# A change to a kernel

A Trainium2 kernel in Tile. Each change is traced through the code before it is run; then its result is given, and at the end why.

## The inputs

From the reference program:

~~~python
D_MODEL = 1024
BATCH = 1
SEQ = 2048
DEPTH = 1
CHUNK = 64
QBLK = 128
MIX_WIDTH = D_MODEL
DIFF_QK_DIM = 64
DIFF_V_DIM = 2 * DIFF_QK_DIM
DIFF_HEADS = (MIX_WIDTH // 2) // DIFF_V_DIM
SB_DIM = 64
SB_HEADS = (MIX_WIDTH // 2) // SB_DIM
NUM_BUCKETS = 32
MAX_DISTANCE = 128
D_FF = ((8 * D_MODEL + 3 * 256 - 1) // (3 * 256)) * 256
EPS = 1e-6
DIFF_Q_COLS = DIFF_HEADS * 2 * DIFF_QK_DIM
DIFF_V_COLS = DIFF_HEADS * DIFF_V_DIM
SB_COLS = SB_HEADS * SB_DIM
IN_COLS = 2 * DIFF_Q_COLS + DIFF_V_COLS + 3 * SB_COLS
SPLIT_POINTS = (DIFF_Q_COLS, 2 * DIFF_Q_COLS, 2 * DIFF_Q_COLS + DIFF_V_COLS,
                2 * DIFF_Q_COLS + DIFF_V_COLS + SB_COLS,
                2 * DIFF_Q_COLS + DIFF_V_COLS + 2 * SB_COLS)
kernel_name = "hymba_diffattn_stickbreaking_block"
_drawn_inputs = setup_inputs
def setup_inputs(seed: int = 0) -> dict:
    key = jax.random.key(seed)
    ks = jax.random.split(key, 20)
    f32 = jnp.float32
    def gain(k, shape):
        return 1.0 + 0.05 * jax.random.normal(k, shape, f32)
    return {
        "x": jax.random.normal(ks[0], (BATCH, SEQ, D_MODEL), f32),
        "norm1_w": gain(ks[1], (DEPTH, D_MODEL)),
        "w_in": jax.random.normal(ks[2], (DEPTH, D_MODEL, IN_COLS), f32) * D_MODEL ** -0.5,
        "q_norm_w": gain(ks[3], (DEPTH, DIFF_QK_DIM)),
        "k_norm_w": gain(ks[4], (DEPTH, DIFF_QK_DIM)),
        "lambda_q1": 0.1 * jax.random.normal(ks[5], (DEPTH, DIFF_QK_DIM), f32),
        "lambda_k1": 0.1 * jax.random.normal(ks[6], (DEPTH, DIFF_QK_DIM), f32),
        "lambda_q2": 0.1 * jax.random.normal(ks[7], (DEPTH, DIFF_QK_DIM), f32),
        "lambda_k2": 0.1 * jax.random.normal(ks[8], (DEPTH, DIFF_QK_DIM), f32),
        "diff_out_norm_w": gain(ks[9], (DEPTH, DIFF_V_DIM)),
        "sb_out_norm_w": gain(ks[10], (DEPTH, SB_DIM)),
        "w_out": jax.random.normal(ks[11], (DEPTH, MIX_WIDTH, D_MODEL), f32) * MIX_WIDTH ** -0.5,
        "norm2_w": gain(ks[12], (DEPTH, D_MODEL)),
        "w_gate": jax.random.normal(ks[13], (DEPTH, D_MODEL, D_FF), f32) * D_MODEL ** -0.5,
        "w_up": jax.random.normal(ks[14], (DEPTH, D_MODEL, D_FF), f32) * D_MODEL ** -0.5,
        "w_down": jax.random.normal(ks[15], (DEPTH, D_FF, D_MODEL), f32) * D_FF ** -0.5,
        "rel_bias": 0.5 * jax.random.normal(ks[16], (NUM_BUCKETS, DIFF_HEADS), f32),
    }
def setup_inputs(seed=0):
    import zlib
    import numpy as np
    out = dict(_drawn_inputs(seed))
    spreads = {}
    factors = {'lambda_q1': 8.0, 'lambda_k2': 3.289}
    for name, (base, spread) in spreads.items():
        noise = np.random.default_rng([zlib.crc32(name.encode()), seed]).standard_normal(out[name].shape)
        drawn = base * np.exp(spread * noise) if base else spread * noise
        out[name] = __import__('jax').numpy.asarray(drawn.astype(out[name].dtype))
    for name, factor in factors.items():
        out[name] = (out[name] * factor).astype(out[name].dtype)
    return out
~~~

## The kernel

This version passes the check below. Parts that the changes do not touch are left out, as marked.

~~~python
# ... lines 1 to 5 stand in the diff
import concourse.tile as tile
from concourse import mybir
from concourse.masks import make_identity
F32 = mybir.dt.float32
F16 = mybir.dt.float16
BF16 = mybir.dt.bfloat16
I32 = mybir.dt.int32
# ... lines 13 to 15 left out
PSUM = bass.MemoryType.PSUM
DRAM = bass.MemoryType.DRAM
S, D, P = 2048, 1024, 128
NT, KT, NC = S // P, D // P, S // 512
FF = 2816
NFG = FF // 256
EPS = 1e-6
LAM0 = 0.8 - 0.6 * math.exp(0.0)
# ... lines 24 to 29 stand in the diff
WT = (4, 7, 10)
LAG0, LAG, PF, CD, CS, LO = 0, 8, 8, 1.0, 1.0, 0.5
KW = {"A": 1.0, "D": 1.0, "P": 1.0}
AHEAD = 2
AHN = 0
QB, KB, ZB, AB, SB, PD = 4, 7, 9, 6, 3, 5
XL = (0, 4, 5, 1, 2, 6, 3)
CU = 3
WE = "AP"
LE, SE, AE = "DP", "D", "P"
def rel_onehot():
    rel = np.arange(383) - 255
    n = np.abs(rel)
    with np.errstate(divide="ignore"):
        nf = np.maximum(n, 1).astype(np.float32)
        large = 8 + (np.log(nf / np.float32(8)) / np.float32(math.log(16.0)) * np.float32(8)).astype(np.int32)
    large = np.minimum(large, 15)
    b = (rel > 0).astype(np.int32) * 16 + np.where(n < 8, n, large)
    oh = np.zeros((32, 384), np.float32)
# ... lines 49 to 61 stand in the diff
        load = {"A": 0.0, "D": 0.0, "P": 0.0}
        def note(e, ns):
            load[e] += ns * KW[e]
        def pick(**cost):
            e = min(cost, key=lambda k: load[k] + cost[k] * KW[k])
# ... lines 67 to 71 left out
        def to16(dst, src, n, engines="ADP", psum=False):
            cost = {"A": 0.84 * n + 110, "D": (1.05 if psum else 0.53) * n + 70, "P": 1.1 * n + 80}
            e = pick(**{k: cost[k] for k in engines})
            if e == "A":
                ACT.copy(dst, src)
            elif e == "D":
                DVE.tensor_copy(dst, src)
            else:
                POOL.tensor_scalar(dst, src, 1.0, 0.0, op0=ALU.mult, op1=ALU.add)
        def tt(dst, a_, b_, op, n, engines="DP"):
            cost = {"D": 1.15 * n + 70, "P": 2.45 * n + 80}
            e = pick(**{k: cost[k] for k in engines})
            (DVE if e == "D" else POOL).tensor_tensor(dst, a_, b_, op)
        def pri(k):
# ... lines 86 to 92 stand in the diff
        def nm(s):
            uid[0] += 1
            return f"{s}{uid[0]}"
        def c1(n=1, name="c"):
            t = cp.tile([P, n], F32, name=nm(name))
# ... lines 98 to 103 stand in the diff
            DVE.tensor_scalar(o[:], a_[:], b_[:], c, op0=ALU.mult, **({} if c is None else {"op1": ALU.mult}))
        def pow2(m, r, p):
            DVE.tensor_scalar(m, m, 1.0e-18, None, op0=ALU.max)
            DVE.tensor_scalar(r.bitcast(I32), m.bitcast(I32), EXPM, EXPM, op0=ALU.bitwise_and, op1=ALU.bitwise_xor)
            DVE.tensor_scalar(p.bitcast(I32), m.bitcast(I32), EXPM, None, op0=ALU.bitwise_and)
        def gain_row(src, n, name, pool=None):
            t = (pool or cp).tile([P, n], F32, name=name, bufs=1)
            ACT.dma_start(t[:], src.partition_broadcast(P))
            return t
        def absmax(dst, src):
            DVE.tensor_reduce(dst, src, op=ALU.max, axis=AX.X, apply_absolute_value=True)
        def rstd(dst, ss, mul, eps):
            n = dst.shape[-1]
            if n > 1:
                ACT.activation(dst, ss, AF.Identity, bias=eps, scale=mul)
            else:
                DVE.tensor_scalar(dst, ss, mul, eps, op0=ALU.mult, op1=ALU.add)
            POOL.tensor_tensor(dst, dst, mhalf[:, :n], ALU.pow)
        def norm_gain(src, w):
            if src is not None:
                SP.dma_start(w, src.partition_broadcast(P))
            m, r, p, r4 = c1(), c1(), c1(), c1()
            absmax(m[:], w)
            pow2(m[:], r[:], p[:])
# ... lines 128 to 138 stand in the diff
            DVE.tensor_scalar(r.bitcast(I32), p.bitcast(I32), EXPM, None, op0=ALU.bitwise_xor)
        def across(dst, pt, cols, where=None):
            k = len(cols)
            with where or nullcontext():
                for j, c in enumerate(cols):
                    PE.matmul(pt[:, P * j : P * j + P], lhsT=c.to_broadcast([P, P]), rhs=id32[:], start=True, stop=True)
            DVE.tensor_reduce(dst, pt[:, : P * k], op=ALU.max, axis=AX.X)
        def scale_begin(pieces, junk=None):
            m0 = sm.tile([P, 4], F32, tag="m0", name=nm("m0"))
            for j, pc in enumerate(pieces):
# ... lines 149 to 169 left out
        def split_weight(hi, lo, st, n, sW, engines="P"):
# ... lines 171 to 185 left out
        def x_ops(xn, xt, half, j, bufs, engines="ADP", tte="DP"):
            def put(o, src):
# ... lines 188 to 192 left out
                SP.dma_start(xcd[half][o : o + k, :, j, :].rearrange("o p n -> p o n"), x16[:, : 1024 * k].rearrange("p (o n) -> p o n", o=k))
            put(0, xn[0])
            yield
# ... lines 196 to 199 left out
            yield
            put(2, xn[1])
            yield
# ... lines 203 to 216 stand in the diff
            dif = s16p.tile([P, P], F16, name="dif", bufs=1)
            DVE.tensor_scalar(dif[:], id32[:], -1.0, None, op0=ALU.mult)
            DVE.tensor_tensor(dif[:, 1:], id32[:, : P - 1], id32[:, 1:], ALU.subtract)
            edge = s16p.tile([P, P], F16, name="edge", bufs=1)
            DVE.memset(edge[:], 0.0)
            DVE.tensor_copy(edge[:, 0:1], id32[:, P - 1 : P])
            diag = s16p.tile([P, 512], F16, name="diag", bufs=1)
            DVE.memset(diag[:], 0.0)
            DVE.tensor_scalar(diag[:, 512 - P :], id32[:], CUM, None, op0=ALU.mult)
            def z4():
                return zp.tile([P, 1028], F32, tag="z4", bufs=ZB, name=nm("z4"))
            def fetch_w(g):
                st = pp.tile([P, KT, 384], F32, tag="wst", bufs=1, name=nm("wst"))
                c0 = (0 if g < 4 else 1536) + 128 * (g % 4)
                for j in range(3):
                    src = a["w_in"][0, :, c0 + 512 * j : c0 + 512 * j + 128].rearrange("(k p) n -> p k n", p=P)
# ... lines 233 to 241 left out
            r_1, p_1, _ = norm_gain(None, w1[:, :D])
            @pri("lw")
            def load_w(g, st=None):
                first = st is not None
# ... lines 246 to 256 left out
                for k in range(0, KT, kn):
                    ks = slice(k, k + kn)
# ... lines 259 to 278 left out
            def proj_tile(G, xt):
# ... lines 280 to 282 left out
                for kt in range(KT):
                    for xi, wi in ((0, 0), (0, 1), (1, 0)):
                        last = PE.matmul(pj[:, :384], lhsT=xv[:, xi, kt, :], rhs=G["w"][:, wi, kt, :], start=n == 0, stop=n == 23)
# ... lines 286 to 290 left out
            def proj_turned(G, xt, pq, pv, r):
                xv = xt[:].rearrange("p (s k n) -> p s k n", s=2, k=KT)
                for c in range(3):
                    n = 0
                    for kt in range(KT):
                        for xi, wi in ((0, 0), (0, 1), (1, 0)):
                            w_, x_ = G["w"][:, wi, kt, 128 * c : 128 * c + 128], xv[:, xi, kt, :]
                            o = pv[:, P * r : P * r + P] if c == 2 else pq[:, 256 * c + P * r : 256 * c + P * r + P]
                            last = PE.matmul(o, lhsT=x_ if c == 2 else w_, rhs=w_ if c == 2 else x_, start=n == 0, stop=n == 23)
# ... lines 300 to 303 left out
            def turned_out(G, pq, pv, qT, kT, v, j, t):
# ... lines 305 to 315 left out
                for m in range(2):
                    h, o = slice(64 * m, 64 * m + 64), slice(64 - 64 * m, 128 - 64 * m)
                    SP.dma_start(kT[o, m].rearrange("p t n -> p (t n)"), yk[0][h].rearrange("p t n -> p (t n)"))
                    for c in (0, 2):
                        SP.dma_start(qT[o, 2 - c + m].rearrange("p t n -> p (t n)"), qT[h, c + m].rearrange("p t n -> p (t n)"))
            def raw_v(G, t):
                r = t % 8
                return G["r"][t // 8].bitcast(F16)[:, 256 * r : 256 * r + 256].rearrange("p (h s e) -> p h s e", h=2, s=2)
            def raw_out(G, src, k, t):
                r = (t + 1 - k) % 8
                rv = G["r"][t // 8].bitcast(F16)[:, 256 * r : 256 * (r + k)].rearrange("p (t h s e) -> p t h s e", t=k, h=2, s=2)
                split_psum(rv[:, :, :, 0, :], rv[:, :, :, 1, :], src.rearrange("p (t h e) -> p t h e", t=k, h=2), P * k)
            @pri("po")
            def steps_out(G, t, after=None):
# ... lines 330 to 336 stand in the diff
                            PE.matmul(d[:, u - t + 1], lhsT=edge[:], rhs=raw_v(G, u - 1)[:, :, s, :], start=False, stop=False, skip_group_check=True)
                    PE.matmul(d, lhsT=dif[:], rhs=rv[:, :, :, 1, :], start=False, stop=True, skip_group_check=True)
                vv = G["v"][t // 4][:, t % 4 - 1 : t % 4 + 1, :].rearrange("p t (h s e) -> p t h s e", h=2, s=2)
                split_psum(vv[:, :, :, 0, :], vv[:, :, :, 1, :], d, 256, 1.0)
            def split_psum(hi, lo, src, n, sc=2.0 ** -11):
                if pick(A=0.84 * n + 60, D=1.05 * n + 70) == "A":
                    ACT.mul(hi, src, sc)
                else:
                    DVE.tensor_scalar(hi, src, sc, None, op0=ALU.mult)
# ... lines 346 to 348 left out
            def proj_out(g, G, pj, B, t):
                st, v, raw = B
# ... lines 351 to 365 left out
            def proj_batch(g, G, B):
                st, v, raw = B
                qT, kT = new_qk()
                if g < 4:
# ... lines 370 to 382 left out
                    for o in range(2):
                        src = rq[:, :, 2 * o : 2 * o + 2, :]
                        d = st[:, 2 * o : 2 * o + 2].rearrange("p c t s e -> p t c s e")
                        to16(d[:, :, :, 0, :], src, 512)
                        tt(d[:, :, :, 1, :], src, d[:, :, :, 0, :], ALU.subtract, 512)
                for T, c in ((qT[:, 2:4], 0), (kT[:], 2)):
                    SP.dma_start_transpose(T.rearrange("p c t n -> p (c t) n"), st[:, c : c + 2].rearrange("p c t s e -> p (c t s e)"))
                for o in (0, 64):
# ... lines 391 to 398 stand in the diff
                    else:
                        xt = pp.tile([P, 2 * D], F16, tag="xt", bufs=3, name=nm("xt"))
                        SP.dma_start(xt[:], xs[t])
                    if t % 4 == 0:
                        v = sp.tile([P, 4, 256], F16, tag="v", bufs=KB, name=nm("v"))
                        G["v"].append(v)
                    if g >= 4 and t % 8 == 0:
                        G["r"].append(bias[:].rearrange("p h n -> p (h n)") if (g, t) in ((5, 0), (6, 8)) else pp.tile([P, 4, 256], F32, tag="raw", name=nm("vr"))[:].rearrange("p t n -> p (t n)"))
                    if turned(g):
                        if t % 4 == 0:
                            qT, kT = new_qk()
                            G["q"].append(qT)
                            G["k"].append(kT)
                        if t % 2 == 0:
                            pq, pv_ = (psj.tile([P, 512], F32, tag="pj", name=nm("pj")) for _ in range(2))
                        end = proj_turned(G, xt, pq, pv_, t % 2)
                        if t % 2 == 0 and t:
                            steps_out(G, t - 1, end)
                        if t % 2 == 1:
                            turned_out(G, pq, pv_, qT, kT, v, t % 4, t)
                        if t == NT - 1:
                            steps_out(G, t)
                        yield
                        continue
                    if t % 4 == 0:
                        st = pp.tile([P, 4, 4, 2, 64], F16, tag="st", name=nm("st"))
                        raw = pp.tile([P, 4, 256], F32, tag="raw", name=nm("raw")) if g < 4 else None
                    pj, end = proj_tile(G, xt)
                    if g >= 4 and t % 2 == 0 and t:
                        steps_out(G, t - 1, end)
                    proj_out(g, G, pj, (st, v, raw), t)
                    if g >= 4 and t == NT - 1:
                        steps_out(G, t)
                    if t % 4 == 3:
                        proj_batch(g, G, (st, v, raw))
                    yield
            @pri("spl")
            def split_t(src, n, he="ADP", le="DP", wide=None, g=0):
# ... lines 437 to 442 left out
                if wide is not None and g < NG - 2 and wide % 4 == 3:
                    aT = pp.tile([P, 4, 4, 2, 64], F16, tag="st", name=nm("aT"))[:].rearrange("p c t s e -> p (c t) (s e)")
                else:
                    aT = sp.tile([P, 16, P], F16, tag="aT", bufs=AB, name=nm("aT"))
# ... lines 447 to 449 left out
            def finish(g, G, i, k, yp, ssum=None):
# ... lines 451 to 480 left out
                note("D", 350 * k + 200)
                SP.dma_start(ms[i - k + 1 : i + 1, :, g, :].rearrange("i p n -> p i n"), mo[:, :k].rearrange("p i s n -> p i (s n)"))
            def fq(g, i):
                k = 2 if g == NG - 1 else 4
                return (i % k, k)
            @pri("sc")
            def score_chunk(G, sc, i, q, m, w):
                terms = ((2 + m, m), (m, m))
                for o, (a_, b_) in enumerate(terms):
# ... lines 490 to 500 stand in the diff
                def probs(i):
                    L = (i + 1) * 128
                    near = max(0, i - 1) * 128
                    nb = i // 8 + 1
                    zs = [[], []]
                    if i % 4 == 0:
                        sums[0] = sm.tile([P, 4, 2], F32, tag="sums", bufs=3, name=nm("sums"))
                    su = sums[0][:, i % 4, :]
                    mx = sm.tile([P, 2, 8], F32, tag="mx", name=nm("mx"))
                    for m in range(2):
                        nx = 0
                        for b in range(nb):
                            n = min(1024, L - 1024 * b)
                            z = z4()
                            for c in range((n + 511) // 512):
                                lo, hi = 512 * c, min(512 * c + 512, n)
# ... lines 517 to 551 left out
                def values(i, aTs, ssum):
                    r, k = fq(g, i)
                    if r == 0:
                        ypd[0] = ps.tile([P, 512], F32, tag="yp", name=nm("yp"))
                    yp = ypd[0]
# ... lines 557 to 560 left out
                held = []
# ... lines 562 to 570 left out
            def sb_attn(g, G):
                last = {}
                front = []
# ... lines 574 to 576 left out
                def stage_a(i, m, b):
# ... lines 578 to 582 left out
                    for c in range((n - 1) // 512, -1, -1):
                        lo, hi = 512 * c, min(512 * c + 512, n)
# ... lines 585 to 598 left out
                        carry = om[:, lo : lo + 1]
                        note("A", 0.85 * w + 250)
                        note("D", 2.1 * w + 150)
                    if i == 0:
                        DVE.memset(om[:, n : n + 1], 0.0)
                        DVE.tensor_tensor(be[:, :n], be[:, :n], om[:, 1 : n + 1], ALU.mult)
                        om = be
                    wide[0] += 1
# ... lines 607 to 613 stand in the diff
                    if i // k not in ypd:
                        ypd[i // k] = ps.tile([P, 512], F32, tag="yp", name=nm("yp"))
                    yp = ypd[i // k]
                    y0 = P * r + 64 * m
                    pv(G, yp, y0, aT, b, n, 128 * m, 64, r == 0 and m == 0 and b == i // 8, False, None if i else G["r"][0].bitcast(F16)[:, :256])
                    if b == 0 and i > 0:
                        for s in range(2):
                            PE.matmul(yp[:, y0 : y0 + 64], lhsT=idc[:], rhs=raw_v(G, i)[:, m, s, :], start=False, stop=r == k - 1 and m == 1 and s == 1, skip_group_check=True)
# ... lines 622 to 625 left out
                done = 0
                for i in range(NT):
                    if i % 4 == 0:
                        level()
                    for b in range(i // 8, -1, -1):
                        for m in range(2):
                            n, aT = stage_a(i, m, b)
# ... lines 633 to 645 left out
            def fresh(t):
# ... lines 647 to 669 left out
            def build_bias():
                oh, rb = z4(), z4()
                POOL.dma_start(oh[0:32, 0:384], a["onehot"])
                POOL.dma_start(rb[0:32, 0:4], a["rel_bias"])
                rbb = rb[0:32, 512:1024].rearrange("p (h n) -> p h n", h=4)
                DVE.tensor_copy(rbb, rb[0:32, 0:4].unsqueeze(2).to_broadcast([32, 4, P]))
                for h in range(4):
                    pt = ps.tile([P, 512], F32, tag="yp", name=nm("bt"))
# ... lines 678 to 687 stand in the diff
            ahead, nq, nx = [], [], [0, 0]
            feed(0)
            Gs = {0: load_w(0, st0)}
# ... lines 691 to 710 left out
            ml, rl, pl = c1(), c1(), c1()
# ... lines 712 to 725 left out
            absmax(mm0[:], mgain[:])
            mpt = psj.tile([P, 512], F32, tag="pj", name=nm("msc"))
            across(mm1[:], mpt, [mm0[:]])
# ... lines 729 to 737 stand in the diff
                            if t == WT[2]:
                                rp2.extend(norm_gain(a["norm2_w"], w2))
                            load_wo(WT.index(t))
# ... lines 741 to 747 stand in the diff
                    next(stream)
                    emitted[0] += 1
                if emitted[0] == NG * NT and len(wos) < 4:
                    for _ in stream:
# ... lines 752 to 754 left out
            def load_wo(n):
                if n in (0, 3):
                    t16 = pp.tile([P, 2 * KT * 384], F16, tag="w16", bufs=2, name=nm("wo"))
                    hi, lo = t16[:, :2048], t16[:, 2048:4096]
                    spare[13 if n == 0 else 14] = t16[:, 4096:6144]
                elif n == 1:
                    t16 = pp.tile([P, KT, 384], F32, tag="wst", bufs=1, name=nm("wo"))[:].rearrange("p k n -> p (k n)").bitcast(F16)
                    hi, lo = t16[:, :2048], t16[:, 2048:4096]
                    spare[12] = t16[:, 4096:6144]
                else:
                    hi, lo = (z4()[:, :1024].bitcast(F16) for _ in range(2))
                sts = [z4(), z4()]
                for q, st in enumerate(sts):
                    SP.dma_start(st[:, :D].rearrange("p (k n) -> p k n", k=4), a["w_out"][0, 512 * q : 512 * q + 512, 256 * n : 256 * n + 256].rearrange("(k p) n -> p k n", p=P))
                rW, pW, ko = c1(), c1(), c1()
                sW = weight_scale([st[:, :D] for st in sts], rW[:], pW[:], psj.tile([P, 512], F32, tag="pj", name=nm("osc")), hi[:, :D].bitcast(mybir.dt.bfloat16))
                for q, st in enumerate(sts):
# ... lines 772 to 784 stand in the diff
                    else:
                        xf = pp.tile([P, 4, 4, 2, 64], F16, tag="st", name=nm("xf"))[:].rearrange("p c t s e -> p (c t s e)").bitcast(F32)
                    SP.dma_start(xf, x[t * P : (t + 1) * P, :])
                    for h in range(2):
                        po = psj.tile([P, 512], F32, tag="pj", name=nm("po"))
                        for n in range(2):
                            q = 0
                            sl = slice(256 * n, 256 * n + 256)
                            for kt in range(KT):
# ... lines 794 to 805 left out
            held = []
            @pri("ox")
            def post(t, xf):
# ... lines 809 to 816 left out
                if t % 2 == 1:
                    for _ in x_ops([z[:, :D].rearrange("p (d n) -> p d n", d=2) for z in held], z4()[:, :D].rearrange("p (d n) -> p d n", d=2), t // 8, t % 8 // 2, lambda: s16p.tile([P, 2048], F16, tag="s16", bufs=SB, name=nm("x16"))[:]):
# ... lines 819 to 821 left out
            advance(NT - LAG0)
            for g in range(NG):
                advance(NT * g + (5 if g >= 4 else 4))
                for fr, i in (diff_attn if g < 4 else sb_attn)(g, Gs[g]):
                    advance(max(NT * g + min(4 * (i // 4 + 1) + (g >= 4), NT), int(NT * (g + 1 + fr) - (LAG * (1 - LF * fr * (g == NG - 1)) if g else LAG0 + (LAG - LAG0) * fr))))
                    while g == NG - 1 and len(wos) == 4 and outs < Gs[g].get("fin", 0) and (outs + 2) * (outs + 3) / 272 < fr - LO:
                        next(op)
                        outs += 1
# ... lines 830 to 835 stand in the diff
            xops = {}
            def open_x(os):
                for o in os:
                    xops[o] = ph2.enter_context(tc.tile_pool(name=f"xp{o}", bufs=1, reuse_waits="tile"))
            open_x(XL[:6])
            fd = ph2.enter_context(tc.tile_pool(name="fd", bufs=2, reuse_waits="tile"))
            pst_n = [0]
            def pst(t):
# ... lines 844 to 846 left out
                return psj.tile([P, 512], F32, tag="pj", name=nm(t))
# ... lines 848 to 850 left out
            front = [None]
            def behind():
# ... lines 853 to 864 left out
            def store(n):
                while len(unsaved) > n:
                    dst, w16 = unsaved.pop(0)
# ... lines 868 to 878 left out
            def load_ffn(half, fg, names, W):
                eng = "ADP" if fg == 0 else WE
# ... lines 881 to 969 left out
            def quad(wv, X, tag, bufs, c11, hooks):
                def at(n):
# ... lines 972 to 1056 left out
            def down(half, units, hs, last, hook=None):
                kd = units[-1][0]["kd"]
                nu = len(units)
                def prod(po, ao, wo, j, start=True):
                    for u, (W, act) in enumerate(units):
                        for q, (xi, wi) in enumerate(((0, 0), (0, 1), (1, 0))):
                            front[0] = PE.matmul(po[:], lhsT=act[:, ao, xi, 128 * j : 128 * j + 128], rhs=W["d"][:, wo, wi, :], start=start and u == 0 and q == 0, stop=u == nu - 1 and q == 2, skip_group_check=not start).ins
# ... lines 1064 to 1067 left out
                def first(j):
# ... lines 1069 to 1112 left out
                b16 = fd.tile([P, 7, 2, 512], F16, tag="wd", bufs=2, name=nm("b16"))[:].rearrange("p o s n -> p (o s n)")
# ... lines 1114 to 1134 left out
                    yield from x_ops([d2(z) for z in (xa, xb)], d2(xt), 1, j, bufs, "AP", "DP")
# ... lines 1136 to 1155 left out
            fp = ph2.enter_context(tc.tile_pool(name="fp", bufs=2, reuse_waits="tile"))
            hp = ph2.enter_context(tc.tile_pool(name="hp", bufs=1, reuse_waits="tile"))
# ... lines 1158 to 1180 left out
                def start(key, *args):
                    chains[key] = load_ffn(*args)
                    go(key)
# ... lines 1184 to 1246 left out
~~~

## The check

Each version is built for the chip and then run in the instruction-level simulator with its race detector on. The run must end, and the outputs must be finite and agree with the reference within bounds. A version can fail by a data race, a semaphore race, a deadlock, NaN or inf, wrong values, a read of memory that it has not written, or a refusal by the build. The simulator fills memory that was never written with NaN and refuses most reads of bytes that still belong to an earlier tile. Tile gives a tile its slot at its first write; tiles of one tag take their slots in the order in which the code first writes them, while other ready work may be reordered; a deadlock over slots is found when the kernel is built. The race detector takes semaphore waits and drains, with what follows from them, as order. Queue order serves between TensorE's matmuls and transposes, except in the row-tile case below; on another engine it does not order a compute instruction's write after an earlier compute instruction's read, whatever the distance. It also counts as data races, when nothing orders them, two engines on one PSUM bank and 32-partition quadrant, reads included; two matmuls from different row tiles of one tiling mode into one bank and quadrant; and two Pool instructions in which different Q7 cores both read or both write the same 16 partitions, the cores being counted from each operand's start partition. A wait on an engine's compute instruction covers its earlier compute instructions. Most reads of SBUF or PSUM bytes last written under another tensor's name are refused, padding included.

## Change 1, to the kernel above

~~~diff
--- before.py
+++ after.py
@@ -1,5 +1,7 @@
-from contextlib import ExitStack, nullcontext
+from bisect import insort
+from contextlib import ExitStack, contextmanager, nullcontext
 import functools
+import heapq
 import math
 import numpy as np
 import concourse.bass as bass
@@ -24,6 +26,9 @@
 EXPM = 0x7F800000
 MASKED = -1.0e30
 CUM = 8192.0
+LAT = {"T": 250.0, "A": 120.0, "D": 120.0, "P": 120.0, "S": 100.0}
+DMA_LAG = 2300.0
+PIECE, LOOK = 680.0, 60
 NG = 8
 PRI = {"sc": 0, "spl": 0, "pv": 0, "fin": 0, "pm": -200, "po": 0, "pb": 0, "lw": 0, "fr": 0, "at": 200, "ox": 0, "wm": 0}
 LF = 2.0
@@ -49,13 +54,357 @@
     oh[b, np.arange(383)] = 1.0
     oh[15, :383] -= 1.0
     return oh
+class Bank:
+    def __init__(self, rec, pool, shape, dtype, kw):
+        self.rec, self.pool, self.args, self.kw, self.tile = rec, pool, (shape, dtype), kw, None
+        tag = kw.get("tag")
+        self.slot = (id(pool), tag if tag is not None else kw["name"])
+        self.cap = kw.get("bufs", pool.bufs if tag is not None else 1)
+        self.psum = pool.psum
+        self.shape, self.dtype = tuple(shape), dtype
+        size = mybir.dt.size(dtype)
+        n = int(np.prod(shape[1:]))
+        self.idx = (np.arange(n, dtype=np.int32) * size).reshape(shape[1:])
+        self.owner = np.full((2, n * size // 2), -1, np.int32)
+        self.readers, self.ops, self.last, self.keep = [], set(), None, False
+    def real(self):
+        if self.tile is None:
+            self.tile = self.pool.pool.tile(*self.args, **self.kw)
+        return self.tile
+    def __getitem__(self, key):
+        return View(self, (0, self.shape[0]), self.idx, self.dtype, ())[key]
+class View:
+    def __init__(self, bank, part, idx, dtype, chain):
+        self.bank, self.part, self.idx, self.dtype, self.chain = bank, part, idx, dtype, chain
+    @property
+    def shape(self):
+        return (self.part[1] - self.part[0],) + self.idx.shape
+    def step(self, part, idx, dtype, *how):
+        return View(self.bank, part, idx, dtype, self.chain + (how,))
+    def real(self):
+        v = self.bank.real()
+        for name, args, kw in self.chain:
+            v = getattr(v, name)(*args, **kw)
+        return v
+    def __getitem__(self, key):
+        ks = key if isinstance(key, tuple) else (key,)
+        if ks == (slice(None),) and not self.chain:
+            return self.step(self.part, self.idx, self.dtype, "__getitem__", (key,), {})
+        a, b, _ = ks[0].indices(self.part[1] - self.part[0])
+        return self.step((self.part[0] + a, self.part[0] + b), self.idx[ks[1:]], self.dtype, "__getitem__", (key,), {})
+    def rearrange(self, pattern, **sizes):
+        def parse(side):
+            out, group = [], None
+            for w in side.replace("(", " ( ").replace(")", " ) ").split():
+                if w == "(":
+                    group = []
+                elif w == ")":
+                    out.append(group)
+                    group = None
+                elif group is None:
+                    out.append([w])
+                else:
+                    group.append(w)
+            return out
+        left, right = (parse(s)[1:] for s in pattern.split("->"))
+        dims = dict(sizes)
+        for g, n in zip(left, self.idx.shape):
+            known = int(np.prod([dims[w] for w in g if w in dims]))
+            for w in g:
+                if w not in dims:
+                    dims[w] = n // known
+        names = [w for g in left for w in g]
+        v = self.idx.reshape([dims[w] for w in names])
+        order = [w for g in right for w in g]
+        v = v.transpose([names.index(w) for w in order]).reshape([int(np.prod([dims[w] for w in g])) for g in right])
+        return self.step(self.part, v, self.dtype, "rearrange", (pattern,), sizes)
+    def bitcast(self, dtype):
+        a, b = mybir.dt.size(self.dtype), mybir.dt.size(dtype)
+        v = self.idx
+        if a > b:
+            v = (v[..., None] + np.arange(0, a, b, dtype=np.int32)).reshape(v.shape[:-1] + (-1,))
+        elif a < b:
+            v = v[..., :: b // a]
+        return self.step(self.part, v, dtype, "bitcast", (dtype,), {})
+    def unsqueeze(self, k):
+        return self.step(self.part, np.expand_dims(self.idx, k - 1), self.dtype, "unsqueeze", (k,), {})
+    def to_broadcast(self, shape):
+        return self.step(self.part, np.broadcast_to(self.idx, shape[1:]), self.dtype, "to_broadcast", (shape,), {})
+class Far:
+    def __init__(self, home, ap, box):
+        self.home, self.ap, self.box = home, ap, box
+        self.shape, self.dtype = ap.shape, ap.dtype
+    def real(self):
+        return self.ap
+    def rearrange(self, *a, **k):
+        return Far(self.home, self.ap.rearrange(*a, **k), self.box)
+class Scratch:
+    def __init__(self, tile, shape):
+        self.tile, self.shape, self.past = tile, shape, []
+    def __getitem__(self, key):
+        ks = key if isinstance(key, tuple) else (key,)
+        box = []
+        for d, n in enumerate(self.shape):
+            k = ks[d] if d < len(ks) else slice(None)
+            box.append(k.indices(n)[:2] if isinstance(k, slice) else (k, k + 1))
+        return Far(self, self.tile[key], box)
+class Pool:
+    def __init__(self, rec, pool, bufs, psum=False):
+        self.rec, self.pool, self.bufs, self.psum = rec, pool, bufs, psum
+    def tile(self, shape, dtype, **kw):
+        if self.rec.on:
+            return Bank(self.rec, self, shape, dtype, kw)
+        return self.pool.tile(shape, dtype, **kw)
+class Op:
+    __slots__ = ("n", "eng", "ns", "calls", "deps", "key", "dma", "table", "first", "last", "left", "users", "after", "psum", "out")
+    @property
+    def ins(self):
+        return self
+    def real(self):
+        return self.out.ins
+class Engine:
+    def __init__(self, rec, real, eng):
+        self.rec, self.engine, self.eng = rec, real, eng
+    def __getattr__(self, name):
+        f = getattr(self.engine, name)
+        def call(*args, **kw):
+            if self.rec.on:
+                return self.rec.note(self.eng, name, f, args, kw)
+            return f(*map(true, args), **{k: true(v) for k, v in kw.items()})
+        return call
+def true(v):
+    return v.real() if isinstance(v, (Bank, View, Far)) else v
+def width(v):
+    return int(np.prod(v.shape[1:]))
+class Recorder:
+    def __init__(self, tc):
+        self.tc, self.on, self.ops, self.boost, self.behind, self.open = tc, False, [], 0, [], None
+    @contextmanager
+    def high_priority(self, k):
+        if not self.on:
+            with self.tc.high_priority(k):
+                yield
+            return
+        self.boost += k
+        yield
+        self.boost -= k
+    @contextmanager
+    def issue_after(self, op):
+        if not self.on:
+            with self.tc.issue_after(op.real() if isinstance(op, Op) else op):
+                yield
+            return
+        self.behind.append(op)
+        yield
+        self.behind.pop()
+    def price(self, eng, name, args, kw):
+        dst = args[0]
+        src = args[1] if len(args) > 1 and hasattr(args[1], "shape") else dst
+        if eng == "S" or name.startswith("dma"):
+            size = int(np.prod(dst.shape)) * mybir.dt.size(dst.dtype)
+            if name == "dma_start_transpose":
+                return 1000 + 0.375 * width(src), 222.0 * width(src) / P, None
+            return {"S": 480, "A": 100, "P": 560}[eng], max(150.0, size / 300.0), None
+        n = max(width(dst), width(src))
+        if eng == "T":
+            if name == "transpose":
+                return 118, None, None
+            r = kw["rhs"]
+            return width(r) / 2.4 * (4 if r.dtype == F32 else 1) + 2, None, None
+        from_psum = isinstance(src, View) and src.bank.psum
+        if eng == "A":
+            f = args[2] if name == "activation" else None
+            t = 195 + 0.84 * n + (40 if f is not None else 0) + (190 if kw.get("accum_out") is not None else 0)
+            return t, None, {AF.Sigmoid: "s", AF.Exp: "e"}.get(f)
+        if eng == "D":
+            if name == "tensor_tensor_scan":
+                return 110 + 2.29 * n, None, None
+            if name == "tensor_tensor_reduce":
+                return 300 + 1.04 * n, None, None
+            if name == "memset":
+                return 100 + 0.5 * n, None, None
+            if n <= 16:
+                return 200, None, None
+            if name == "tensor_copy":
+                return 100 + (1.05 if from_psum else 0.6) * n, None, None
+            if name == "tensor_scalar":
+                return (290 if kw.get("accum_out") is not None else 150) + (1.05 if from_psum else 0.6) * n, None, None
+            if name in ("tensor_tensor", "scalar_tensor_tensor") and not from_psum:
+                return 130 + 1.35 * n, None, None
+            return 150 + 1.07 * n, None, None
+        if n <= 16:
+            return (420 + 165 * n if name == "tensor_tensor" else 400), None, None
+        return ((170 + 2.0 * n) if name == "tensor_tensor" else 120 + 1.2 * n), None, None
+    def note(self, eng, name, f, args, kw):
+        writes, reads = [args[0]], [v for v in args[1:] if isinstance(v, (Bank, View, Far))]
+        if name == "tensor_tensor_reduce":
+            writes.append(reads.pop())
+        for k, v in kw.items():
+            if isinstance(v, (Bank, View, Far)):
+                (writes if k == "accum_out" else reads).append(v)
+        ns, dma, table = self.price(eng, name, args, kw)
+        deps = {o.n for o in self.behind}
+        psum = None
+        for v in reads:
+            self.touch(v, deps, None)
+        for v in writes:
+            self.touch(v, deps, self.ops)
+            if eng == "T":
+                psum = v.bank
+        g = self.open
+        if psum is not None and psum.last is not None:
+            deps.add(psum.last.n)
+        if g is not None and eng == "T" and g.psum is psum and g.ns + ns <= PIECE and max(deps, default=-1) <= g.n:
+            op = g
+            deps.discard(g.n)
+            op.ns += ns
+            op.deps |= deps
+            op.calls.append((f, args, kw))
+        else:
+            op = Op()
+            op.n, op.eng, op.ns, op.calls, op.deps, op.key = len(self.ops), eng, ns, [(f, args, kw)], deps, len(self.ops) - self.boost
+            op.dma, op.table, op.psum, op.out = dma, table, psum, None
+            self.ops.append(op)
+            if eng == "T":
+                self.open = op
+        if psum is not None:
+            psum.last = op
+        for v in reads:
+            self.mark(v, op, False)
+        for v in writes:
+            self.mark(v, op, True)
+        return op
+    def where(self, v):
+        v = v if isinstance(v, View) else v[:]
+        u = v.idx.reshape(-1) // 2
+        if mybir.dt.size(v.dtype) == 4:
+            u = np.concatenate((u, u + 1))
+        return slice(v.part[0] // 64, (v.part[1] - 1) // 64 + 1), u
+    def touch(self, v, deps, write):
+        if isinstance(v, Far):
+            for o, box, w in v.home.past:
+                if (write is not None or w) and all(a < d and c < b for (a, b), (c, d) in zip(box, v.box)):
+                    deps.add(o)
+            return
+        if not isinstance(v, (Bank, View)):
+            return
+        b = v if isinstance(v, Bank) else v.bank
+        h, u = self.where(v)
+        own = np.unique(b.owner[h][:, u])
+        deps.update(int(o) for o in own if o >= 0)
+        if write is not None:
+            lo, hi = u.min(), u.max()
+            mask = None
+            for o, rh, ru, rl, rm in b.readers:
+                if rm < lo or rl > hi or rh.stop <= h.start or h.stop <= rh.start or o in deps:
+                    continue
+                if mask is None:
+                    mask = np.zeros(b.owner.shape[1], bool)
+                    mask[u] = True
+                if mask[ru].any():
+                    deps.add(o)
+    def mark(self, v, op, write):
+        if isinstance(v, Far):
+            v.home.past.append((op.n, v.box, write))
+            return
+        if not isinstance(v, (Bank, View)):
+            return
+        b = v if isinstance(v, Bank) else v.bank
+        b.ops.add(op.n)
+        h, u = self.where(v)
+        if write:
+            b.owner[h, u] = op.n
+        else:
+            b.readers.append((op.n, h, u, u.min(), u.max()))
+        if b not in self.banks:
+            self.banks[b] = None
+    def start(self):
+        self.on, self.ops, self.banks = True, [], {}
+    def order(self):
+        ops = self.ops
+        for o in ops:
+            o.deps.discard(o.n)
+            o.users, o.left, o.first, o.last, o.after = [], len(o.deps), [], [], 0.0
+        for o in ops:
+            for d in o.deps:
+                ops[d].users.append(o)
+        queue, room, held = {}, {}, {}
+        for b in sorted(self.banks, key=lambda b: min(b.ops)):
+            b.first = ops[min(b.ops)]
+            b.first.first.append(b)
+            queue.setdefault(b.slot, []).append(b)
+            room[b.slot] = b.cap
+            held[b] = len(b.ops)
+            for o in b.ops:
+                ops[o].last.append(b)
+        events = [(0.0, n, "ready", o) for n, o in enumerate(ops) if not o.left]
+        heapq.heapify(events)
+        count = len(ops)
+        ready = {e: [] for e in "TADPS"}
+        free = dict.fromkeys(ready, True)
+        ring, table, done = 0.0, None, []
+        def can(o):
+            return all(b in queue[b.slot][: room[b.slot]] for b in o.first)
+        while events:
+            now = events[0][0]
+            while events and events[0][0] <= now:
+                _, _, kind, o = heapq.heappop(events)
+                if kind == "ready":
+                    insort(ready[o.eng], o, key=lambda o: o.key)
+                elif kind == "idle":
+                    free[o] = True
+                else:
+                    for b in o.last:
+                        held[b] -= 1
+                        if not held[b] and not b.keep:
+                            room[b.slot] += 1
+                    for u in o.users:
+                        u.left -= 1
+                        u.after = max(u.after, now + (0 if u.eng == o.eng else LAT[o.eng]))
+                        if not u.left:
+                            count += 1
+                            heapq.heappush(events, (u.after, count, "ready", u))
+            for e in ready:
+                if not free[e]:
+                    continue
+                o = next((o for o in ready[e][:LOOK] if can(o)), None)
+                if o is None:
+                    continue
+                for b in o.first:
+                    queue[b.slot].remove(b)
+                    room[b.slot] -= 1
+                ready[e].remove(o)
+                done.append(o)
+                free[e] = False
+                ns = o.ns
+                if o.table is not None and o.table != table:
+                    table = o.table
+                    ns += 1300
+                end = now + ns
+                if o.dma is not None:
+                    ring = max(ring, now) + o.dma
+                    end = max(ring, now + ns + DMA_LAG)
+                count += 2
+                heapq.heappush(events, (now + ns, count - 1, "idle", e))
+                heapq.heappush(events, (end, count, "end", o))
+        assert len(done) == len(ops), (len(done), len(ops), [(e, [(o.n, o.calls[0][0].__name__) for o in r[:3]]) for e, r in ready.items()])
+        self.span = now
+        return done
+    def issue(self):
+        done = self.order()
+        self.on = False
+        with self.tc.manual_schedule():
+            for o in done:
+                for f, args, kw in o.calls:
+                    o.out = f(*map(true, args), **{k: true(v) for k, v in kw.items()})
 def block(tc, a, out):
     nc = tc.nc
-    PE, ACT, DVE, POOL, SP = nc.tensor, nc.scalar, nc.vector, nc.gpsimd, nc.sync
+    rec = Recorder(tc)
+    PE, ACT, DVE, POOL, SP = (Engine(rec, e, c) for e, c in ((nc.tensor, "T"), (nc.scalar, "A"), (nc.vector, "D"), (nc.gpsimd, "P"), (nc.sync, "S")))
     top = ExitStack()
     with top:
-        cp = top.enter_context(tc.tile_pool(name="cp", bufs=1))
-        sm = top.enter_context(tc.tile_pool(name="sm", bufs=8))
+        cp = Pool(rec, top.enter_context(tc.tile_pool(name="cp", bufs=1)), 1)
+        sm = Pool(rec, top.enter_context(tc.tile_pool(name="sm", bufs=8)), 8)
         dr = top.enter_context(tc.tile_pool(name="dr", bufs=1, space=DRAM))
         x = a["x"][0]
         uid = [0]
@@ -86,7 +435,7 @@
             def deco(f):
                 @functools.wraps(f)
                 def g(*args):
-                    with tc.high_priority(PRI[k]) if PRI[k] else nullcontext():
+                    with rec.high_priority(PRI[k]) if PRI[k] else nullcontext():
                         return f(*args)
                 return g
             return deco
@@ -98,6 +447,7 @@
             return t
         id32 = cp.tile([P, P], F32, name="id32")
         make_identity(nc, id32[:])
+        rec.start()
         mhalf = c1(16, "mh")
         DVE.memset(mhalf[:], -0.5)
         def times(o, a_, b_, c=None):
@@ -128,11 +478,11 @@
             DVE.tensor_scalar(r4[:], r[:], 4.0, None, op0=ALU.mult)
             DVE.tensor_scalar(w, w, r4[:], None, op0=ALU.mult)
             return r, p, r4
-        xs = dr.tile([NT, P, 2 * D], F16, name="xs")
-        hd = dr.tile([NT, P, D], F32, name="hd")
-        split = dr.tile([NFG, 3, P, 7 * 2 * 512], F16, name="split")
-        xcd = [dr.tile([7, P, 4, D], F16, name=f"xcd{h}") for h in range(2)]
-        ms = dr.tile([NT, P, KT, 256], F16, name="ms")
+        xs = Scratch(dr.tile([NT, P, 2 * D], F16, name="xs"), [NT, P, 2 * D])
+        hd = Scratch(dr.tile([NT, P, D], F32, name="hd"), [NT, P, D])
+        split = Scratch(dr.tile([NFG, 3, P, 7 * 2 * 512], F16, name="split"), [NFG, 3, P, 7 * 2 * 512])
+        xcd = [Scratch(dr.tile([7, P, 4, D], F16, name=f"xcd{h}"), [7, P, 4, D]) for h in range(2)]
+        ms = Scratch(dr.tile([NT, P, KT, 256], F16, name="ms"), [NT, P, KT, 256])
         def exponents(m, r, p):
             DVE.tensor_scalar(p.bitcast(I32), m.bitcast(I32), 1, EXPM, op0=ALU.logical_shift_right, op1=ALU.bitwise_and)
             DVE.tensor_scalar(p, p, 2.0 ** 64, None, op0=ALU.mult)
@@ -203,14 +553,14 @@
             put(4, xt)
             yield
             put(6, xn[0][:, 0:1])
-        psj = top.enter_context(tc.tile_pool(name="psj", bufs=2, space=PSUM, side="right"))
+        psj = Pool(rec, top.enter_context(tc.tile_pool(name="psj", bufs=2, space=PSUM, side="right")), 2, True)
         pjs = ExitStack()
-        pp = pjs.enter_context(tc.tile_pool(name="pp", bufs=2, side="right"))
+        pp = Pool(rec, pjs.enter_context(tc.tile_pool(name="pp", bufs=2, side="right")), 2)
         with ExitStack() as ph1:
-            sp = ph1.enter_context(tc.tile_pool(name="sp", bufs=2))
-            ps = ph1.enter_context(tc.tile_pool(name="ps", bufs=2, space=PSUM))
-            zp = ph1.enter_context(tc.tile_pool(name="zp", bufs=1))
-            s16p = ph1.enter_context(tc.tile_pool(name="s16p", bufs=1))
+            sp = Pool(rec, ph1.enter_context(tc.tile_pool(name="sp", bufs=2)), 2)
+            ps = Pool(rec, ph1.enter_context(tc.tile_pool(name="ps", bufs=2, space=PSUM)), 2, True)
+            zp = Pool(rec, ph1.enter_context(tc.tile_pool(name="zp", bufs=1)), 1)
+            s16p = Pool(rec, ph1.enter_context(tc.tile_pool(name="s16p", bufs=1)), 1)
             bias = s16p.tile([P, 4, 256], F32, name="bias", bufs=1)
             idc = s16p.tile([P, P], F16, name="idc", bufs=1)
             DVE.tensor_scalar(idc[:], id32[:], CUM, None, op0=ALU.mult)
@@ -330,7 +680,7 @@
                 r = (t - 1) % 8
                 rv = G["r"][t // 8].bitcast(F16)[:, 256 * r : 256 * (r + 2)].rearrange("p (t h s e) -> p t h s e", t=2, h=2, s=2)
                 d = ps.tile([P, 512], F32, tag="sc", bufs=4, name=nm("sd"))[:, :256].rearrange("p (t h e) -> p t h e", t=2, h=2)
-                with tc.issue_after(after) if after is not None else nullcontext():
+                with rec.issue_after(after) if after is not None else nullcontext():
                     PE.matmul(d, lhsT=dif[:], rhs=rv[:, :, :, 0, :], start=True, stop=False, skip_group_check=True)
                     for u in range(max(t - 1, 1), t + 1):
                         for s in range(2):
@@ -391,8 +741,8 @@
                     SP.dma_start(qT[o : o + 64, 0:2].rearrange("p c t n -> p (c t n)"), qT[64 - o : 128 - o, 2:4].rearrange("p c t n -> p (c t n)"))
                 G["q"].append(qT)
                 G["k"].append(kT)
-            def proj(g, G, fresh=None):
-                for t in range(NT):
+            def proj(g, G, fresh=None, t0=0):
+                for t in range(t0, NT):
                     if fresh is not None:
                         feed(t)
                         xt = ahead.pop(0)
@@ -490,11 +840,12 @@
                     last = PE.matmul(sc[:, : 128 * w].rearrange("p (t n) -> p t n", n=P), lhsT=G["q"][i // 4][:, a_, i % 4, :], rhs=G["k"][q][:, b_, 0:w, :], start=o == 0, stop=o == len(terms) - 1)
                 return last.ins
             @pri("pv")
-            def pv(G, yp, y0, aT, b, n, o, wd, start, stop, raw=None):
+            def pv(G, yp, y0, aT, b, n, o, wd, start, stop, raw=None, at=None):
                 nb = n // P
                 for j in range(nb):
                     v = G["v"][2 * b + j // 4][:, j % 4, :] if raw is None else raw
-                    for q, (a_, v_) in enumerate(((j, o), (j, o + wd), (nb + j, o))):
+                    h_, l_ = (j, nb + j) if at is None else at[j]
+                    for q, (a_, v_) in enumerate(((h_, o), (h_, o + wd), (l_, o))):
                         PE.matmul(yp[:, y0 : y0 + wd], lhsT=aT[:, a_, :], rhs=v[:, v_ : v_ + wd], start=start and j == 0 and q == 0, stop=stop and j == nb - 1 and q == 2, skip_group_check=True)
             def diff_attn(g, G):
                 @pri("at")
@@ -607,7 +958,7 @@
                     return n, split_t(om[:, :n], n, "A", "P", wide[0] if g < NG - 1 else None, g)
                 ypd = {}
                 def stage_b(i, m, b, n, aT):
-                    with tc.issue_after(front[-1]):
+                    with rec.issue_after(front[-1]):
                         stage_c(i, m, b, n, aT)
                 def stage_c(i, m, b, n, aT):
                     r, k = fq(g, i)
@@ -678,10 +1029,10 @@
                     PE.matmul(pt[:, :384], lhsT=rbb[:, h, :], rhs=oh[0:32, 0:384], start=True, stop=True)
                     bt = z4()
                     DVE.tensor_copy(bt[:, :384], pt[:, :384])
-                    bd = dr.tile([P, 384], F32, name=nm("bd"))
+                    bd = Scratch(dr.tile([P, 384], F32, name=nm("bd")), [P, 384])
                     POOL.dma_start(bd[:], bt[:, :384])
-                    ap = bd[:]
-                    skew = bass.AP(tensor=ap.tensor, offset=ap.offset + 127, ap=[[383, P], [1, 256]])
+                    ap = bd[:].ap
+                    skew = Far(bd, bass.AP(tensor=ap.tensor, offset=ap.offset + 127, ap=[[383, P], [1, 256]]), [(0, P), (0, 384)])
                     POOL.dma_start(bias[:, h, :], skew)
                 DVE.tensor_scalar(bias[:], bias[:], ikz[:], None, op0=ALU.mult)
                 DVE.memset(bias[0:64, :, 192:256], MASKED)
@@ -729,9 +1080,9 @@
             pow2(mm1[:], r_m[:], p_m[:])
             DVE.tensor_scalar(r_m[:], r_m[:], 16.0, None, op0=ALU.mult)
             DVE.tensor_scalar(mgain[:], mgain[:], r_m[:], None, op0=ALU.mult)
-            def proj_stream():
-                for g in range(NG):
-                    for t, _ in enumerate(proj(g, Gs[g], fresh if g == 0 else None)):
+            def proj_stream(g0, t0):
+                for g in range(g0, NG):
+                    for t, _ in enumerate(proj(g, Gs[g], fresh if g == 0 else None, t0 if g == g0 else 0), t0 if g == g0 else 0):
                         if g == 0 and t == 0:
                             build_bias()
                         if g == NG - 1 and t in WT:
@@ -741,7 +1092,7 @@
                         if t == PF and g + 1 < NG:
                             Gs[g + 1] = load_w(g + 1)
                         yield
-            stream = proj_stream()
+            stream = proj_stream(0, 0)
             emitted = [0]
             def advance(n):
                 while emitted[0] < min(n, NG * NT):
@@ -772,13 +1123,15 @@
                     o = slice(D * q, D * q + D)
                     split_weight(hi[:, o], lo[:, o], st[:, :D], D, sW, "AP")
                 times(ko, pW, p_m, 2.0 ** -16)
+                for z in (hi, lo):
+                    z.bank.keep = True
                 wos.append([z.rearrange("p (k n) -> p k n", k=KT) for z in (hi, lo)])
                 kos.append(ko)
             w2 = bias[:].rearrange("p h n -> p (h n)")
             def out_proj():
                 for t in range(NT):
                     mt = pp.tile([P, 2 * D], F16, tag="xt", bufs=3, name=nm("mt"))[:].rearrange("p (k n) -> p k n", k=KT)
-                    with tc.high_priority(PRI["wm"]) if PRI["wm"] else nullcontext():
+                    with rec.high_priority(PRI["wm"]) if PRI["wm"] else nullcontext():
                         mts.append(SP.dma_start(mt, ms[t]))
                     if t in spare:
                         xf = spare[t].bitcast(F32)
@@ -830,6 +1183,7 @@
             while outs < 12:
                 next(op)
                 outs += 1
+            rec.issue()
         with ExitStack() as ph2:
             ps2 = ph2.enter_context(tc.tile_pool(name="ps2", bufs=2, space=PSUM, reuse_waits="tile"))
             fw = ph2.enter_context(tc.tile_pool(name="fw", bufs=2, reuse_waits="tile"))
~~~

### Trace

1. The hunks, in order.
- Imports: `insort`, `contextmanager`, `heapq`.
- Constants `LAT`, `DMA_LAG`, `PIECE, LOOK = 680.0, 60`.
- New classes `Bank`, `View`, `Far`, `Scratch`, `Pool`, `Op`, `Engine`, `Recorder`: phase-1 instructions are recorded, ordered by a list scheduler and emitted under `tc.manual_schedule()`.
- Engines wrapped; `cp`, `sm` wrapped; `pri` uses `rec.high_priority`.
- `rec.start()` after `make_identity`.
- DRAM tiles `xs, hd, split, xcd, ms` wrapped in `Scratch`.
- Pools `psj` (PSUM, 2), `pp`, `sp`, `ps` (PSUM), `zp`, `s16p` wrapped.
- `steps_out`, `stage_b`, `out_proj`: `rec.issue_after`, `rec.high_priority`.
- `proj(t0=0)`, `pv(at=None)`, `proj_stream(0, 0)`: new arguments.
- `build_bias`: `bd` and `skew` as `Scratch` and `Far`.
- `load_wo`: `z.bank.keep = True`.
- `rec.issue()` at the end of `ph1`.

2. New arguments. With `at is None`, `h_, l_ = (j, nb + j)` gives the old triples. `proj_stream(0, 0)` gives `range(0, NT)` and `enumerate(..., 0)`. The arithmetic is unchanged.

3. Are data dependencies recorded? `touch` adds the owner of every 2-byte unit read or written, and for a write the overlapping readers. `where` doubles the units for a 4-byte dtype: an F32 column 3 has offset 12, units 6 and 7. Partitions go by 64-halves, which is coarser than needed and adds edges. A write to `h[64:128]` sets only `owner[1]`. `accum_out` goes to `writes`. For `tensor_tensor_reduce`, `reads.pop()` takes the last positional operand; those calls are left out. The real `id32` is an AP, untracked, and written before `rec.start()`. For `skew`, the box `[(0, P), (0, 384)]` overlaps the write `bd[:]`, so the read depends on `POOL.dma_start(bd[:], ...)`.

4. Can merging matmuls break an accumulation group? Every PE write adds `deps.add(psum.last.n)`, so matmuls into one `Bank` keep program order. In `proj_tile` each matmul costs 384/2.4 + 2 = 162 ns. Four fit in 680 (648), so 24 matmuls form 6 pieces, chained, with `start=n == 0` in the first. A merge needs `max(deps) <= g.n`, so no later producer is skipped. A reader recorded between two merged calls would depend on the whole piece; if a later call overwrote its bytes, `deps` would hold the reader, whose number exceeds `g.n`, and the merge is refused. Distinct PSUM tiles are padded to their own bank, so interleaved pieces do not clear each other's written-bits. `yp` keeps its shared-bank order through the same chain.

5. Does `order()` finish? A slot count returns at the `"end"` of a bank's last op, and `can(o)` admits the first `room` banks of the queue: with `room = 2` and queue `[b1, b2, b3]`, `b2` may start before `b1`, never `b3`. The earliest unallocated bank stays admissible whenever `room > 0`, and earlier banks are admitted no later than program order requires, so progress mirrors the passing order. The risk is `ready[e][:LOOK]`: an admissible op hidden behind 60 blocked ones. Keys follow program order apart from boosts of 200 and -200, so the oldest pending op lies near the front. The `assert len(done) == len(ops)` would stop the build only if that failed.

6. Are the caps right? `cap` is `kw["bufs"]`, else the pool's count for a tag, else 1 for an untagged name. Untagged `cp.tile(name=nm(...))` calls have unique names, so 1 suffices. Tags `pj` 2, `yp` 2, `sc` 4 make 8 banks, as before.

7. Tiles that outlive `rec.issue()`. `out_proj` has run 12 of 16 tiles; tiles 12 to 15 run in phase 2 and read `wos`, `spare[12..14]`, `kos`. `keep` holds `w16` (n = 0, 3: both slots), `wst` (n = 1), and two of the nine `z4` slots (n = 2). `spare[13]`, `spare[14]`, `spare[12]` are views of those same banks, so they are kept too. After `load_wo(3)` and `load_wo(1)` no printed line requests `w16` or `wst` again. `load_wo(0)` at g = 7, t = 4 takes the slot of group 6's weights, which are finished; group 7 holds the other. `load_wo(3)` needs group 7's slot, free after its last projection.

8. The `z4` pair of n = 2 belongs to `zp`, entered on `ph1`, which exits right after `rec.issue()`. The same lifetime held in the passing version, but there the tile object was created at `z4()`; here `Bank.real()` creates it during `issue`, still inside `ph1`, and caches it in `self.tile`. Phase 2 replays the chain on the cached tile, so the bytes are read under the name that wrote them.

9. Unkept banks crossing the boundary. `held` takes two tiles and is consumed at `t % 2 == 1`; 12 is even, so the pair is closed after t = 11 unless `post` lags, and those lines are left out. A bank read after `issue` but not kept would be counted free in the model, while Tile holds it until phase 2; only a later request in the recording for that slot could then block. `c1` tiles have unique names and never share.

10. Does the emitted order fit Tile's slots? `done` is ordered by start time. A bank's first op starts after the `"end"` of all ops of the bank it replaces, so in `done` every access to the old tile precedes the new first write. At any point of `done` live tiles per tag are at most `cap`. Tiles are created by `real()` at first use in `done`, so creation order equals first-write order. A linear order with this property has no slot cycle.

11. Semaphores and PSUM pairs. No explicit wait is added or removed; the calls still pass through Tile, which traces accesses in the `done` order, a topological order of step 3's edges. The skill's page "PSUM — Partial Sum Buffer" warns that two engines on one bank and quadrant collide even as readers. `split_psum` reads one tile from ACT and then another engine; these are same-tensor pairs, which Tile serializes. The bias matmul uses 32 rows from partition 0 into its own `yp` tile, one row tile per bank.

12. Python-level use of views. `View` offers `shape`, slicing, `rearrange`, `bitcast`, `unsqueeze`, `to_broadcast`. `note` takes `args[0]` as output, true for all printed calls. `price` reads `kw["rhs"]`, given by keyword in each printed matmul. `last.ins` returns the `Op`, and `issue_after` unwraps it with `real()` once recording is off. In phase 2 `true` unwraps `View` and `Far` operands. `bias` reused as `G["r"]` and `w2` is one `Bank`, so its write-after-read edges come from `readers`. Left-out lines may use other methods; they are not visible.

13. Weighing. No printed line gives a certain fault. Possible ones, in the order met: the `order()` assert or an unsupported view method at build; a slot cycle from an unkept tile crossing into phase 2; a race left by the manual order. The riskiest new access is phase 2 reading `wos` and `spare` after reordering, closed by `z.bank.keep = True`; accumulation order is closed by `deps.add(psum.last.n)`. The forecast is a pass, with a build refusal or deadlock as the main alternatives.

Verdict before the run: it passes the check (chance of passing: 62 in 100).

### Result

The version deadlocked.

~~~text
DeadlockException: Deadlock detected!
Tile z42141_149 (needed by I-150, InstMemset from kernel.py::399) is waiting for a slot of tag 'z4' of pool 'zp' (bufs=9); all of that tag's slots are held by z41508_139, z41513_141, z41824_145, z41829_147, z42_98, z43_104, z44_143, z457_102, z458_122.
If the tiles on a line above must be live at the same time, raise bufs= for their tag or give some of them another tag.
  line 1597, in kernel: with tile.TileContext(nc, schedule_with_timeline_sim=True) as tc:
~~~

## Trying a fix

At `I-150`, a memset on `z42141` finds all nine `z4` slots held. Besides five early names, the holders are `z41508`, `z41513`, `z41824` and `z41829`: pairs 5 apart, the pairs 316 apart, and `z42141` is 317 further on. They are likely the `om` tiles of both heads at `i == 0` in `sb_attn`. `DVE.memset(om[:, n : n + 1], 0.0)` touches a column that earlier ops likely left alone, so `touch` gives it no dependency and it is ready at time 0. `can` tests only `o.first`, which `b.first = ops[min(b.ops)]` attaches to the bank's earliest recorded op. The memset passes unadmitted, yet `real()` and its write take a slot. Step 10 assumed otherwise. Every op of a bank must follow its first; adding the edge in `order` covers all tags.

~~~diff
--- before.py
+++ after.py
@@ -323,4 +323,8 @@
     def order(self):
         ops = self.ops
+        for b in self.banks:
+            head = min(b.ops)
+            for n in b.ops:
+                ops[n].deps.add(head)
         for o in ops:
             o.deps.discard(o.n)
~~~

Each bank's admitted op now precedes all its others, so the model's count of `room` matches the slots that Tile gives out. The new edges run from lower to higher op numbers, hence no cycle; the self-edge is discarded. Early memsets also leave the `LOOK` window. No storage is added. What remains open is what the deadlock hid: an unkept tile read after `rec.issue()`, or a race or view fault in later emission. Chance of passing: 70 in 100.

The patched version passed the check.

The run confirms that ordering each bank's ops after its first ends the deadlock; the patched version was not run on a chip. That the late tiles are `om`, and that its column `n` is untouched before the memset, rests on left-out lines. The patch cures the fault. It orders more than admission strictly needs: ops on disjoint bytes of a tile now wait in the model for the bank's first op to end. Recorder and reordering stay.

## Why change 1 failed

The rule comes from the code: one op per bank is charged with the slot, so that op has to come first in `done`, because Tile gives the tile its slot at whichever write is emitted first. In the kernel before the change, Tile first wrote tiles of one tag in code order, and an input-free memset could not take a slot hundreds of tiles ahead. The refusal comes during the build.

On a chip. The build stops while the instructions are being ordered, so no program exists and nothing reaches a chip.

The trace in hindsight. Step 10 went wrong: "At any point of `done` live tiles per tag are at most `cap`." The sentence before it, on a bank's first op, holds for the op that is first in the code, which need not be the first in `done`; so its conclusion, that every access to the old tile precedes the new first write, is false too. Step 13 looked for a slot cycle only in tiles that cross into phase 2.

Step 3 listed the edges of `touch` without asking about an op left with none. Step 5's "progress mirrors the passing order" describes only the model's `room`, whose count finished while Tile's slots ran out.

The counts hold: 162 ns, four calls in 648 ns, and 8 PSUM banks.

Other suspects were the `LOOK` window (step 5) and unkept tiles crossing into phase 2 (step 9). Those lines stand unchanged in the patched version and did not fail there.

To carry over. When a change reorders instructions with its own model of pool slots, check that every access to a tile, including a write to bytes no earlier op touched, is issued after the op that the model charges with the slot, or that the model charges the slot to whichever write it issues first. An input-free `memset` is the first case to test.
